# A change to a kernel

A Trainium2 kernel in Tile for eight cores. Each change is traced through the code before it is run; then its result is given, and at the end why.

## The inputs

From the reference program:

~~~python
D_MODEL = 1024
BATCH = 1
SEQ = 512
DEPTH = 2
D_MIX = D_MODEL
D_A = D_MIX // 2
N_HEADS_A = 8
HEAD_DIM_A = D_A // N_HEADS_A
CHUNK = 128
D_B = D_MIX - D_A
N_GROUPS_B = 8
HYENA_ORDER = 2
N_PROJ_B = HYENA_ORDER + 1
SHORT_K = 3
IN_COLS = 2 * D_A + N_PROJ_B * D_B
FILTER_EMB = 33
FILTER_BANDS = (FILTER_EMB - 1) // 2
FILTER_WIDTH = 64
FILTER_OUT_SCALE = 0.1
DECAY_TARGET = 1e-2
FAST_DECAY_PCT = 0.3
SLOW_DECAY_PCT = 1.5
MAX_DECAY = math.log(DECAY_TARGET) / FAST_DECAY_PCT
MIN_DECAY = math.log(DECAY_TARGET) / SLOW_DECAY_PCT
D_FF = 2816
HALF_STEP = 0.5
RMS_EPS = 1e-6
LN_EPS = 1e-5
kernel_name = 'hybrid_gmlp_hyena_macaron_encoder'
_drawn_inputs = setup_float32
def setup_float32(seed: int = 0) -> dict:
    key = jax.random.key(0)
    ks = iter(jax.random.split(key, 40))
    def nrm(shape, scale):
        return jax.random.normal(next(ks), shape, jnp.float32) * scale
    def gain(shape):
        return 1.0 + nrm(shape, 0.05)
    L = DEPTH
    return {
        'x': nrm((BATCH, SEQ, D_MODEL), 1.0),
        'ffn1_pre_g': gain((L, D_MODEL)),
        'ffn1_w_gate': nrm((L, D_MODEL, D_FF), D_MODEL ** -0.5),
        'ffn1_w_up': nrm((L, D_MODEL, D_FF), D_MODEL ** -0.5),
        'ffn1_w_down': nrm((L, D_FF, D_MODEL), D_FF ** -0.5),
        'ffn1_post_g': gain((L, D_MODEL)),
        'mix_pre_g': gain((L, D_MODEL)),
        'mix_w_in': nrm((L, D_MODEL, IN_COLS), D_MODEL ** -0.5),
        'gmlp_ln_g': gain((L, D_A)),
        'gmlp_ln_b': nrm((L, D_A), 0.02),
        'gmlp_w_s': nrm((L, N_HEADS_A, CHUNK, CHUNK), CHUNK ** -0.5),
        'gmlp_b_s': gain((L, N_HEADS_A, CHUNK)),
        'hy_conv_w': nrm((L, SHORT_K, N_PROJ_B * D_B), SHORT_K ** -0.5),
        'hy_conv_b': nrm((L, N_PROJ_B * D_B), 0.02),
        'hy_filt_w1': nrm((L, FILTER_EMB, FILTER_WIDTH), FILTER_EMB ** -0.5),
        'hy_filt_b1': nrm((L, FILTER_WIDTH), 0.1),
        'hy_filt_w2': nrm((L, FILTER_WIDTH, FILTER_WIDTH), FILTER_WIDTH ** -0.5),
        'hy_filt_b2': nrm((L, FILTER_WIDTH), 0.1),
        'hy_filt_w3': nrm((L, FILTER_WIDTH, FILTER_WIDTH), FILTER_WIDTH ** -0.5),
        'hy_filt_b3': nrm((L, FILTER_WIDTH), 0.1),
        'hy_filt_freq': gain((L, FILTER_WIDTH)),
        'hy_filt_w_out': nrm((L, FILTER_WIDTH, HYENA_ORDER * 2 * D_B), FILTER_OUT_SCALE * FILTER_WIDTH ** -0.5),
        'hy_skip': nrm((L, HYENA_ORDER, D_B), 0.5),
        'mix_w_out': nrm((L, D_MIX, D_MODEL), D_MIX ** -0.5),
        'mix_post_g': gain((L, D_MODEL)),
        'ffn2_pre_g': gain((L, D_MODEL)),
        'ffn2_w_gate': nrm((L, D_MODEL, D_FF), D_MODEL ** -0.5),
        'ffn2_w_up': nrm((L, D_MODEL, D_FF), D_MODEL ** -0.5),
        'ffn2_w_down': nrm((L, D_FF, D_MODEL), D_FF ** -0.5),
        'ffn2_post_g': gain((L, D_MODEL)),
    }
def setup_float32(seed=0):
    import zlib
    import numpy as np
    out = dict(_drawn_inputs(seed))
    spreads = {}
    factors = {'gmlp_ln_b': 4.33}
    for name, (base, spread) in spreads.items():
        noise = np.random.default_rng([zlib.crc32(name.encode()), seed]).standard_normal(out[name].shape)
        drawn = base * np.exp(spread * noise) if base else spread * noise
        out[name] = __import__('jax').numpy.asarray(drawn.astype(out[name].dtype))
    for name, factor in factors.items():
        out[name] = (out[name] * factor).astype(out[name].dtype)
    return out
def setup_inputs():
    return {k: jnp.asarray(v).astype(jnp.bfloat16) for k, v in setup_float32(0).items()}
~~~

## The kernel

This version passes the check below. Parts that the changes do not touch are left out, as marked.

~~~python
import math
import ml_dtypes
import numpy as np
import concourse.bass as bass
from concourse import mybir
BF = mybir.dt.bfloat16
F32 = mybir.dt.float32
ALU = mybir.AluOpType
ACTF = mybir.ActivationFunctionType
AX = mybir.AxisListType
GROUPS = [list(range(8))]
ALL8 = ("core_a", "core_b", "hbm")
L = 2
KM = [128, 128, 96]
TWO_PI = 2.0 * math.pi
MAGIC = 1.5 * 2.0**23
def input_shard_spec():
    col = (None, None, ALL8)
    return {
        "ffn1_w_gate": col, "ffn1_w_up": col, "ffn1_w_down": (None, ALL8, None),
        "ffn2_w_gate": col, "ffn2_w_up": col, "ffn2_w_down": (None, ALL8, None),
        "gmlp_ln_g": (None, ALL8), "gmlp_ln_b": (None, ALL8),
        "gmlp_w_s": (None, ALL8, None, None), "gmlp_b_s": (None, ALL8, None),
        "hy_skip": (None, None, ALL8),
    }
# ... lines 26 to 41 left out
        [np.eye(128).astype(bf).view(np.uint16), blk.astype(np.float32).view(np.uint16)], axis=1)
    mk = nc.inline_tensor
    return {
        "zT": mk(np.ascontiguousarray(z.T).astype(bf), name="c_zT"),
        "dec": mk(dec, name="c_dec"),
        "F": mk(fmat.astype(bf), name="c_F"),
        "FT": mk(np.ascontiguousarray(fmat.T).astype(bf), name="c_FT"),
        "c1": mk(c1.view(bf), name="c_c1"),
    }
def kq(j):
    return (j % 4) * 2 + j // 4
def weave(gen, points, hooks=None, finish=True):
    hooks = {} if hooks is None else hooks
    for i, p in enumerate(points):
        f = (lambda: next(gen, None)) if i + 1 < len(points) or not finish else (lambda: run(gen))
        hooks.setdefault(p, []).append(f)
    return hooks
def run(gen):
    for _ in gen:
        pass
class K:
    def __init__(self, tc, ins, outs):
        self.tc, self.nc, self.ins, self.out = tc, tc.nc, ins, outs[0]
        self.gates = {}
    def dep(self, later, earlier):
        self.tc.add_manual_dep(
            later.ins, earlier.ins.name,
            mybir.DependencyInfo(mybir.DependencyClass.Sync, mybir.DependencyReason.DATA),
            reason="pace",
        )
    def mm_tile(self, shape, dt=F32):
        return self.ps.tile(shape, dt, tag="mm", bufs=4, name="mmps")
    def warm(self, n, tag="wm"):
        ps = self.ps.tile([128, 512], F32, tag=tag, bufs=4 if tag == "mm" else 1, name="wm")
        for _ in range(n):
            self.nc.tensor.matmul(ps[:], lhsT=self.zeros[:, 0:128], rhs=self.zeros[:], start=True, stop=True)
    def load(self, dst, src, after=None):
        d = self.nc.sync.dma_start(out=dst, in_=src)
        if after is not None:
            self.dep(d, after)
        return d
    def table(self, func):
        t = self.sm.tile([128, 1], F32, tag="tab", bufs=1, name="tab")
        self.nc.scalar.activation(out=t[:], in_=self.mhalf, func=func)
    def ffn_weights(self, pre, l):
        p = self.wp
        wg = p.tile([128, 8, 352], BF, name=f"{pre}g{l}")
        wu = p.tile([128, 8, 352], BF, name=f"{pre}u{l}")
        wd = p.tile([128, 3, 1024], BF, name=f"{pre}d{l}")
        return wg, wu, wd
    def load_gu(self, pre, l, w, after=None, half=None, pieces=None):
        pieces = range(4) if half is None and pieces is None else pieces if half is None else (2 * half, 2 * half + 1)
        for i in pieces:
            k = i // 2 * 4
            dst, nm = ((w[0], "_w_gate"), (w[1], "_w_up"))[i % 2]
            src = self.ins[pre + nm][l].rearrange("(k p) n -> p k n", p=128)
            self.load(dst[:, k:k + 4, :], src[:, k:k + 4], after)
    def load_dn(self, pre, l, w, after=None):
        src = self.ins[pre + "_w_down"][l]
        self.load(w[2][:, 0:2, :], src[0:256, :].rearrange("(k p) n -> p k n", p=128), after)
        self.load(w[2][0:96, 2, :], src[256:352, :], after)
    def load_win(self, l, after=None):
        src = self.ins["mix_w_in"][l].rearrange("(k p) (b c) -> b p k c", p=128, c=512)
        for i, b in enumerate((2, 3, 0, 4, 1)):
            self.load(self.win[l][:, :, i], src[b][:, :, bass.ds(self.pid * 64, 64)], after)
    def load_wout(self, l, after=None):
        src = self.ins["mix_w_out"][l]
        self.load(self.wout[l][0:64, :], src[bass.ds(self.pid * 64, 64), :], after)
        self.load(self.wout[l][64:128, :], src[bass.ds(self.pid * 64 + 512, 64), :], after)
    def rsqrt(self, v, tag):
        r = self.sm.tile([128, 1], F32, tag=tag, bufs=2, name=tag)
        self.nc.gpsimd.tensor_tensor(out=r[:], in0=v, in1=self.mhalf, op=ALU.pow)
        return r
    def scaled(self, x, r2):
        h = self.sm.tile([128, 256], BF, tag="h", bufs=2, name="h")
        self.nc.vector.tensor_scalar(out=h[:], in0=x[:], scalar1=r2[:], scalar2=None, op0=ALU.mult)
        return h
    def send_h(self, half, h, pre_idx):
        nc, tc = self.nc, self.tc
        tp = [self.ps.tile([128, 128], BF, tag="bt", bufs=2, name="tp") for _ in range(2)]
        for u in range(2):
            nc.tensor.transpose(tp[u][:], h[:, u * 128:(u + 1) * 128], self.ident)
        hT = [self.sm.tile([128, 32, 4], BF, tag=f"hT{u}", bufs=2, name="hT") for u in range(2)]
        ev = self.ev[half]
        with tc.collective(replica_groups=GROUPS, shared_outs=[e[:] for e in ev], sems=2, stream=f"ag{half}") as cc:
            for u in range(2):
                g = self.cv[:, pre_idx * 8:(pre_idx + 1) * 8].rearrange("d (q u) -> d u q", u=2)[:, u, :]
                ev_done = nc.vector.tensor_tensor(
                    out=hT[u][:].rearrange("d x q -> d q x"), in0=tp[u][:].rearrange("d (q x) -> d q x", q=4),
                    in1=g.unsqueeze(2).broadcast_to([128, 4, 32]), op=ALU.mult,
                )
                n = cc.remote_dma_broadcast_einops(
                    ev[u][:], hT[u][:].rearrange("d x q -> d (x q)"), remote_sem=cc.sems[u], repeat="R p f -> S p R f")
            for u in range(2):
                cc.wait_inc(cc.sems[u], n, acquire=[ev[u][:]])
        return ev_done
    def norm_local(self, half):
        nc = self.nc
        xt, h0 = self.xt[half], self.h0[half]
        p = self.sm.tile([128, 2, 2], F32, tag="np", bufs=2, name="np")
        dg = []
        for t in range(2):
            for c in range(2):
                xs = xt[:, t, c * 512:(c + 1) * 512]
                acc = p[:, t, c:c + 1]
                if c == 1:
                    junk = self.sm.tile([128, 512], F32, tag="fa", bufs=1, name="fa")
                    nc.vector.scalar_tensor_tensor(out=junk[:], in0=xs, scalar=1.0 / 1024, in1=xs, op0=ALU.mult,
                                                   op1=ALU.mult, accum_out=acc)
                else:
                    junk = self.sm.tile([128, 512], BF, tag="junkN", bufs=2, name="junkN")
                    nc.scalar.activation(out=junk[:], in_=xs, func=ACTF.Square, scale=1.0 / 32, accum_out=acc)
        yield
        for t in range(2):
            v = self.sm.tile([128, 1], F32, tag="nv", bufs=2, name="nv")
            nc.vector.tensor_scalar(out=v[:], in0=p[:, t, 0:1], scalar1=p[:, t, 1:2], scalar2=1e-6,
                                    op0=ALU.add, op1=ALU.add)
            dg.append(self.rsqrt(v[:], "nr"))
        yield
        for t in range(2):
            d = self.sm.tile([128, 128], BF, tag="nd", bufs=2, name="nd")
            nc.vector.tensor_scalar(out=d[:], in0=self.ident, scalar1=dg[t][:], scalar2=None, op0=ALU.mult)
            dg[t] = d
        yield
        for t in range(2):
            ts = slice(t * 128, (t + 1) * 128)
            for g in range(2):
                ps = self.mm_tile([128, 4, 128])
                for i in range(4):
                    b = g * 4 + i
                    nc.tensor.matmul(ps[:, i, :], lhsT=xt[:, t, b * 128:(b + 1) * 128], rhs=dg[t][:], start=True, stop=True)
                if g == 0 or half == 1:
                    gs = slice(g * 4, g * 4 + 4)
                    nc.vector.tensor_tensor(out=h0[:, gs, ts], in0=ps[:],
                                            in1=self.cv[:, gs].unsqueeze(2).broadcast_to([128, 4, 128]), op=ALU.mult)
                else:
                    for i in range(4):
                        nc.scalar.activation(out=h0[:, 4 + i, ts], in_=ps[:, i, :], func=ACTF.Copy,
                                             scale=self.cv[:, 4 + i:5 + i])
            yield
    def own_norm(self):
        nc = self.nc
        st = self.sm.tile([128, 2], F32, tag="st0", bufs=1, name="st0")
        for half in range(2):
            nc.vector.tensor_copy(self.x[half][:], self.xb[half][:])
            junk = self.sm.tile([128, 256], BF, tag="junkA2", bufs=2, name="junkA2")
            nc.scalar.activation(out=junk[:], in_=self.xb[half][:], func=ACTF.Square, accum_out=st[:, half:half + 1])
        yield
        pm = self.ps.tile([128, 4], F32, tag="bt", bufs=2, name="pm")
        nc.tensor.matmul(pm[:, 0:2], lhsT=self.blk, rhs=st[:], start=True, stop=True)
        for half in range(2):
            nc.vector.tensor_scalar(out=self.msx[half][:], in0=pm[:, half:half + 1], scalar1=1e-6, scalar2=None, op0=ALU.add)
    def exchange(self, half, part):
        tc = self.tc
        rv = self.rv[half]
        with tc.collective(replica_groups=GROUPS, shared_outs=[r[:] for r in rv], sems=2, stream=f"rs{half}") as cc:
            for c in range(2):
                n = cc.remote_dma_broadcast_einops(
                    rv[c][:], part[c][:].rearrange("p q t n -> p (q t) n"), remote_sem=cc.sems[c],
                    rearrange="R (S p) f n -> S (f p) R n")
            for c in range(2):
                cc.wait_inc(cc.sems[c], n, acquire=[rv[c][:]])
    def sum_pe(self, rv, tag):
        s = self.mm_tile([128, 128]) if tag == "mm" else self.ps.tile([128, 128], F32, tag="bs", bufs=1, name="s")
        for r in range(8):
            self.summed = self.nc.tensor.matmul(s[:], lhsT=self.ident, rhs=rv[:, r, :], start=(r == 0), stop=(r == 7))
        return s
    def boundary(self, half, kind, l, pre_idx, fast=False, defer=False, late=True):
        nc = self.nc
        scale = 1.0 if kind == 1 else 0.5
        rv, x = self.rv[half], self.x[half]
        st = self.st[half]
        sx = self.sm.tile([128, 2, 2], F32, tag="sx", bufs=2, name="sx")
        sg = self.sm.tile([128, 256], F32, tag="sg", bufs=2, name="sg")
        junk = lambda t, dt: self.sm.tile([128, 128], dt, tag=t, bufs=2, name=t)
        cs = [slice(0, 128), slice(128, 256)]
        def square(c, s):
            nc.scalar.activation(out=junk("junkA", BF)[:], in_=s[:], func=ACTF.Square, accum_out=st[:, c:c + 1])
        def gained(c, s):
            nc.vector.scalar_tensor_tensor(out=sg[:, cs[c]], in0=s[:], scalar=scale, in1=self.post[kind][:, l, cs[c]],
                                           op0=ALU.mult, op1=ALU.mult)
        def cross(c):
            if pre_idx is not None:
                nc.scalar.activation(out=junk("junkA", BF)[:], in_=sg[:, cs[c]], func=ACTF.Square,
                                     accum_out=sx[:, 1, c:c + 1])
                nc.vector.scalar_tensor_tensor(out=junk("junkV", F32)[:], in0=sg[:, cs[c]], scalar=2.0, in1=x[:, cs[c]],
                                               op0=ALU.mult, op1=ALU.mult, accum_out=sx[:, 0, c:c + 1])
        if fast:
            s0 = self.sum_pe(rv[0], "mm")
            square(0, s0)
            gained(0, s0)
            yield
            s1 = self.sum_pe(rv[1], "bs")
            square(1, s1)
            gained(1, s1)
            cross(0)
            cross(1)
        else:
            s0 = self.sm.tile([128, 128], F32, tag="trs", bufs=2, name="trs")
            nc.vector.tensor_reduce(out=s0[:], in_=rv[0][:].rearrange("p r n -> p n r"), axis=AX.X, op=ALU.add)
            square(0, s0)
            gained(0, s0)
            cross(0)
            yield
            s1 = self.sum_pe(rv[1], "bs")
            square(1, s1)
            gained(1, s1)
            cross(1)
        yield
        pm = self.ps.tile([128, 4], F32, tag="bt", bufs=2, name="pm")
        nc.tensor.matmul(pm[:, 0:3], lhsT=self.blk, rhs=st[:], start=True, stop=True)
        v1 = self.sm.tile([128, 1], F32, tag="v1", bufs=2, name="v1")
        nc.vector.tensor_reduce(out=v1[:], in_=pm[:, 0:3], axis=AX.X, op=ALU.add)
        r = self.rsqrt(v1[:], "r1")
        if pre_idx is None:
            yield
            xo = self.sm.tile([128, 256], BF, tag="h", bufs=2, name="xo")
            nc.vector.scalar_tensor_tensor(out=xo[:], in0=sg[:], scalar=r[:], in1=x[:], op0=ALU.mult, op1=ALU.add)
            self.send_out(half, xo)
            return
        if not defer:
            yield
        pm2 = self.ps.tile([128, 4], F32, tag="bt", bufs=2, name="pm2")
        nc.tensor.matmul(pm2[:], lhsT=self.blk, rhs=sx[:].rearrange("p k c -> p (k c)"), start=True, stop=True)
        cx = self.sm.tile([128, 2], F32, tag="cx", bufs=2, name="cx")
        nc.vector.tensor_reduce(out=cx[:], in_=pm2[:].rearrange("p (k c) -> p k c", k=2), axis=AX.X, op=ALU.add)
        if defer:
            yield
            yield from self.send_unscaled(half, pre_idx, sg, r, cx)
            return
        t1 = self.sm.tile([128, 1], F32, tag="t1", bufs=2, name="t1")
        nc.vector.tensor_scalar(out=t1[:], in0=cx[:, 1:2], scalar1=r[:], scalar2=cx[:, 0:1], op0=ALU.mult, op1=ALU.add)
        v2 = self.sm.tile([128, 1], F32, tag="v2", bufs=2, name="v2")
        nc.vector.tensor_scalar(out=v2[:], in0=t1[:], scalar1=r[:], scalar2=self.msx[half][:], op0=ALU.mult, op1=ALU.add)
        r2 = self.rsqrt(v2[:], "r2")
        nc.vector.scalar_tensor_tensor(out=x[:], in0=sg[:], scalar=r[:], in1=x[:], op0=ALU.mult, op1=ALU.add)
        nc.gpsimd.tensor_copy(self.msx[half][:], v2[:])
        yield
        h = self.scaled(x, r2)
        if late:
            yield
        self.hT_done = self.send_h(half, h, pre_idx)
    def send_unscaled(self, half, pre_idx, sg, r, cx):
        nc, tc = self.nc, self.tc
        x = self.x[half]
        h = self.sm.tile([128, 256], BF, tag="h", bufs=2, name="h")
        for u in range(2):
            c = slice(u * 128, u * 128 + 128)
            nc.vector.scalar_tensor_tensor(out=h[:, c], in0=sg[:, c], scalar=r[:], in1=x[:, c], op0=ALU.mult, op1=ALU.add)
        self.hT_done = self.send_h(half, h, pre_idx)
        yield
        t1 = self.sm.tile([128, 1], F32, tag="t1", bufs=2, name="t1")
        nc.vector.tensor_scalar(out=t1[:], in0=cx[:, 1:2], scalar1=r[:], scalar2=cx[:, 0:1], op0=ALU.mult, op1=ALU.add)
        v2 = self.sm.tile([128, 1], F32, tag="v2", bufs=2, name="v2")
        nc.vector.tensor_scalar(out=v2[:], in0=t1[:], scalar1=r[:], scalar2=self.msx[half][:], op0=ALU.mult, op1=ALU.add)
        r2 = self.rsqrt(v2[:], "r2")
        nc.vector.scalar_tensor_tensor(out=x[:], in0=sg[:], scalar=r[:], in1=x[:], op0=ALU.mult, op1=ALU.add)
        d2 = self.sm.tile([32, 32], F32, tag="d2", bufs=2, name="d2")
        nc.gpsimd.tensor_scalar(out=d2[:], in0=self.ident[0:32, 0:32], scalar1=r2[0:32], scalar2=None, op0=ALU.mult)
        nc.gpsimd.tensor_copy(self.msx[half][:], v2[:])
        yield
        pr = self.mm_tile([128, 32])
        nc.tensor.matmul(pr[:], lhsT=self.ones32[:], rhs=d2[:], start=True, stop=True)
        mine = self.sm.tile([128, 32], F32, tag="rmine", bufs=2, name="rmine")
        nc.scalar.copy(out=mine[:], in_=pr[:])
        R = self.R
        with tc.collective(replica_groups=GROUPS, shared_outs=[R[:]], sems=1, stream=f"st{half}") as cc:
            n = cc.remote_dma_broadcast_einops(R[:], mine[:], remote_sem=cc.sems[0], repeat="R p f -> S p R f")
            cc.wait_inc(cc.sems[0], n, acquire=[R[:]])
    def send_out(self, half, xo):
        tc, nc = self.tc, self.nc
        ev = self.xt[half][:].rearrange("p t (r n) -> p (t r) n", r=4)
        with tc.collective(replica_groups=GROUPS, shared_outs=[ev], sems=1, stream=f"ag{half}") as cc:
            n = cc.remote_dma_broadcast_einops(ev, xo[:], remote_sem=cc.sems[0], repeat="R p f -> S p R f")
            cc.wait_inc(cc.sems[0], n, acquire=[ev])
    def store_out(self, half, after=None):
        nc, ev = self.nc, self.xt[half][:].rearrange("p t (r n) -> p (t r) n", r=4)
        dst = self.out[0, half * 256:(half + 1) * 256, :].rearrange("(r s) (q n) -> q s r n", r=8, q=4)
        for q in range(4):
            eng = nc.sync if q % 2 == 0 or half == 0 else nc.scalar
            d = eng.dma_start(out=dst[q], in_=ev[q * 32:q * 32 + 32])
            if after is not None:
                self.dep(d, after)
    def tok(self, half, j):
        return self.ev[half][j // 4][:].rearrange("p r (x q) -> p (r x) q", q=4)[:, :, j % 4]
    def hview(self, half, j, first):
        src = self.h0[half][:, j, :] if first else self.tok(half, j)
        return src.rearrange("p (r t x) -> p t r x", r=8, t=2)
    def ffn_half(self, w, half, kind, l, hooks, R=None):
        nc = self.nc
        wg, wu, wd = w
# ... lines 333 to 336 left out
        aT = self.sm.tile([128, 3, 256], BF, tag=f"aT{half}", bufs=1, name="aT")
        point = 0
        def at():
            nonlocal point
            self.last = mm
            for f in hooks.get(point, ()):
                f()
            point += 1
        for m in range(3):
            M = KM[m]
            for i, wt in enumerate((wg, wu)):
# ... lines 348 to 355 left out
                if i == 0:
                    sil = self.sm.tile([128, 256], BF, tag="sil", bufs=3, name="sil")
                    pre = ps
                    if R is not None:
                        pre = self.sm.tile([128, 256], F32, tag="gpre", bufs=2, name="gpre")
# ... lines 361 to 370 left out
        def down(ps, k, i, qs):
            K = KM[k]
            nc.tensor.matmul(ps, lhsT=aT[:K, k, (i % 2) * 128:(i % 2) * 128 + 128], rhs=self.cols(wd[:K, k, :], i // 2)[:, qs],
                             start=(k == 0), stop=(k == 2))
# ... lines 375 to 396 left out
    def part_tiles(self, half):
        return [self.sm.tile([128, 4, 2, 128], BF, tag=f"part{half}{c}", bufs=1, name="part") for c in range(2)]
    def cols(self, w, c):
        return w.rearrange("k (q c n) -> k c q n", q=4, c=2)[:, c]
    def put_part(self, part, ps, i, act=(0,)):
        o = part[i // 2][:, :, i % 2, :]
        src = ps[:].rearrange("p (a n) -> p a n", a=4)
        if i in act:
            self.nc.scalar.copy(out=o, in_=src)
        else:
            self.nc.vector.tensor_copy(o, src)
    def in_a(self, l, half):
        nc, w = self.nc, self.win[l]
        ps = self.mm_tile([128, 256])
        for j in range(8):
            nc.tensor.matmul(ps[:], lhsT=w[:, kq(j), 0:2, :],
                             rhs=self.tok(half, j), start=(j == 0), stop=(j == 7))
        nc.vector.tensor_copy(self.p01[:, 1 + half * 256:1 + (half + 1) * 256], ps[:])
    def in_v(self, l, half):
        nc, w = self.nc, self.win[l]
        ps = self.mm_tile([128, 2, 64])
        for t in range(2):
            for j in range(8):
                nc.tensor.matmul(ps[:, t, :], lhsT=self.tok(half, j)[:, t * 128:(t + 1) * 128],
                                 rhs=w[:, kq(j), 4, :], start=(j == 0), stop=(j == 7))
        return ps
    def gelu_v(self, half, ps):
        self.nc.scalar.activation(out=self.vg[half][:], in_=ps[:], func=ACTF.Gelu)
    def stats_v(self, half):
        nc, tc = self.nc, self.tc
        vg = self.vg[half]
        vst = self.sm.tile([128, 4], F32, tag=f"vst{half}", bufs=1, name="vst")
        nc.vector.tensor_reduce(out=vst[:, 0:2], in_=vg[:], axis=AX.X, op=ALU.add)
        sq = self.sm.tile([128, 2, 64], F32, tag="vsq", bufs=2, name="vsq")
        nc.vector.tensor_tensor(out=sq[:], in0=vg[:], in1=vg[:], op=ALU.mult)
        nc.vector.tensor_reduce(out=vst[:, 2:4], in_=sq[:], axis=AX.X, op=ALU.add)
        va = self.vall[half]
        with tc.collective(replica_groups=GROUPS, shared_outs=[va[:]], sems=1, stream=f"st{half}") as cc:
            n = cc.remote_dma_broadcast_einops(va[:], vst[:], remote_sem=cc.sems[0], repeat="R p f -> S p R f")
            cc.wait_inc(cc.sems[0], n, acquire=[va[:]])
    def in_b(self, l, half):
        nc, w = self.nc, self.win[l]
        ps = self.mm_tile([128, 256])
        for j in range(8):
            mm = nc.tensor.matmul(ps[:], lhsT=w[:, kq(j), 2:4, :],
                                  rhs=self.tok(half, j), start=(j == 0), stop=(j == 7))
        nc.scalar.copy(out=self.p2[64:128, 1 + half * 256:1 + (half + 1) * 256], in_=ps[64:128, :])
        nc.scalar.activation(out=self.ug[:, half * 256:(half + 1) * 256], in_=ps[0:64, :], func=ACTF.Gelu)
        self.gates[("in", l, half)] = mm
    def conv01(self, l, lo, hi):
        nc = self.nc
        ps = self.mm_tile([128, hi - lo, 128])
        for n in range(lo, hi):
            for k in range(3):
                nc.tensor.matmul(ps[:, n - lo, :], lhsT=self.p01[:, n * 128 + k:n * 128 + k + 128],
                                 rhs=self.dg[:, l * 3 + k, :], start=(k == 0), stop=(k == 2))
        for c in (slice(0, 64), slice(64, 128)):
            nc.vector.tensor_tensor(out=self.zc[:, lo:hi, c], in0=ps[:, :, c],
                                    in1=self.cb[:, l:l + 1, c].broadcast_to([128, hi - lo, 64]), op=ALU.add)
    def conv2(self, l, half):
        nc = self.nc
        hs = slice(64, 128)
        lo, hi = (0, 255) if half == 0 else (255, 512)
        ps = self.mm_tile([128, 512])
        for k in range(3):
            nc.tensor.matmul(ps[:, 0:hi - lo], lhsT=self.dg[hs, 6 + l * 3 + k, :], rhs=self.p2[hs, lo + k:hi + k],
                             start=(k == 0), stop=(k == 2))
        nc.scalar.activation(out=self.p2c[hs, lo:hi], in_=ps[hs, 0:hi - lo], func=ACTF.Identity,
                             bias=self.cv[hs, 60 + l:61 + l])
    def gmlp_norm(self, half):
        nc = self.nc
        tl = lambda n, w: self.sm.tile([128, w], F32, tag=n, bufs=2, name=n)
# ... lines 469 to 481 left out
        vn = self.sm.tile([128, 2, 64], BF, tag="vn", bufs=2, name="vn")
# ... lines 483 to 486 left out
    def gmlp_mix(self, l, half, vn):
        nc = self.nc
        ps = self.mm_tile([128, 2, 128])
        for t in range(2):
            nc.tensor.matmul(ps[0:64, t, :], lhsT=vn[:, t, :], rhs=self.wsT[:, l, :], start=True, stop=True)
        return ps
    def gmlp_gate(self, l, half, ps):
        nc = self.nc
        tg = self.sm.tile([64, 2, 128], F32, tag="tg", bufs=2, name="tg")
        nc.vector.scalar_tensor_tensor(
            out=tg[:], in0=ps[0:64], scalar=self.cv[0:64, 60 + l:61 + l],
            in1=self.E[:, l, :].unsqueeze(1).broadcast_to([64, 2, 128]), op0=ALU.mult, op1=ALU.add)
        nc.vector.tensor_tensor(out=self.ym_view(half, slice(0, 64)),
                                in0=tg[:].rearrange("p n (r t x) -> p (n r) t x", t=2, x=16),
                                in1=self.ug[:, half * 256:(half + 1) * 256].rearrange("p (r t x) -> p r t x", t=2, x=16),
                                op=ALU.mult)
    def ym_view(self, half, rows):
        return self.ym[rows, half].rearrange("c t (r x) -> c r t x", r=8)
    def spectrum_mul(self, l, o, z, fill=None):
        nc = self.nc
        Us = []
        for g in range(2):
            U = self.mm_tile([128, 2, 2, 64])
# ... lines 510 to 517 left out
        for g in range(2):
            Ub = self.sm.tile([128, 2, 2, 64], BF, tag="hU", bufs=2, name="hU")
# ... lines 520 to 524 left out
        for g in range(2):
            Ub = Ubs[g]
            A = self.sm.tile([128, 2, 2, 64], BF, tag="hA", bufs=2, name="hA")
            B = self.sm.tile([128, 2, 2, 64], BF, tag="hB", bufs=2, name="hB")
            Y = self.sm.tile([128, 2, 2, 64], BF, tag=f"hY{g}", bufs=2, name="hY")
# ... lines 530 to 536 left out
    def hyena1(self, l, fill, late):
# ... lines 538 to 544 left out
        z1 = self.sm.tile([128, 4, 64], BF, tag="z1", bufs=1, name="z1")
# ... lines 546 to 569 left out
        for half in range(2):
            self.gate2(half, y2)
    def gate2(self, half, y2):
        c = slice(half * 256, half * 256 + 256)
        self.nc.vector.tensor_tensor(out=self.ym_view(half, slice(64, 128)),
                                     in0=y2[half][64:128, :].rearrange("p (r t x) -> p r t x", t=2, x=16),
                                     in1=self.p2c[64:128, c].rearrange("p (r t x) -> p r t x", t=2, x=16), op=ALU.mult)
    def out_proj(self, l, half):
        nc = self.nc
        part = self.part_tiles(half)
        for i in range(4):
            ps = self.mm_tile([128, 512])
            nc.tensor.matmul(ps[:], lhsT=self.ym[:, half, i % 2, :], rhs=self.cols(self.wout[l][:], i // 2),
                             start=True, stop=True)
            self.put_part(part, ps, i, (0, 2))
        self.exchange(half, part)
    def filters(self):
# ... lines 587 to 589 left out
        for i in range(3):
            ps = self.ps.tile([128, 512], F32, tag="wm", bufs=1, name="fps")
            nc.tensor.matmul(ps[:], lhsT=lhs, rhs=h[:], start=True, stop=True)
            a = self.sm.tile([128, 512], F32, tag="fa", bufs=1, name="fa")
            nc.scalar.activation(out=a[:], in_=ps[:], func=ACTF.Identity, scale=self.fq[:], bias=self.fb[:, i:i + 1])
            yield
            k = self.sm.tile([128, 512], F32, tag="fk", bufs=1, name="fk")
            nc.vector.tensor_scalar(out=k[:], in0=a[:], scalar1=MAGIC, scalar2=MAGIC, op0=ALU.add, op1=ALU.subtract)
            nc.gpsimd.tensor_tensor(out=a[:], in0=a[:], in1=k[:], op=ALU.subtract)
            yield
            h = self.sm.tile([128, 512], BF, tag="fh", bufs=2, name="fh")
            nc.scalar.activation(out=h[:], in_=a[:], func=ACTF.Sin, scale=6.283185)
            if i < 2:
                lhs = self.fwb[:, i, :]
            self.fh = h
            yield
    def prep_taps(self):
        nc = self.nc
        self.fwp = self.cp.tile([128, 2, 2, 2, 64], BF, name="fwp")
        w = self.fwo[:].rearrange("r (o d) c -> r d o c", d=2)
        for k, j, sign in ((0, 0, 1.0), (0, 1, 1.0), (1, 0, 1.0), (1, 1, -1.0)):
            d = nc.gpsimd.tensor_scalar(out=self.fwp[:, k, j], in0=w[:, k], scalar1=sign, scalar2=None, op0=ALU.mult)
            self.dep(d, self.last)
    def taps(self, l, split=False):
# ... lines 614 to 616 left out
        sd = self.sm.tile([128, 4, 2, 2, 64], BF, tag="fs", bufs=2, name="fs")
        flat = lambda t: t.rearrange("r j o c -> r (j o c)")
        pss = []
        for n2 in range(2):
            ps = self.ps.tile([128, 2, 2, 2, 64], F32, tag="wm", bufs=1, name="tapps") if n2 == 0 or not split else \
# ... lines 622 to 627 left out
            if split:
                pss.append(ps)
                yield
            else:
                self.taps_out(l, sd, n2, ps)
                yield
        if split:
            self.taps_out(l, sd, 1, pss[1])
            yield
            self.taps_out(l, sd, 0, pss[0])
        self.tap = sd
    def taps_out(self, l, sd, n2, ps):
# ... lines 640 to 645 left out
        if n2 == 0:
            lag0 = self.sm.tile([1, 2, 64], F32, tag="lag0", bufs=1, name="lag0")
# ... lines 648 to 652 left out
    def spectrum(self, l):
        nc = self.nc
        sd = self.tap
        for c, dst in enumerate((self.Kr[l], self.Ki[l])):
            ps = self.mm_tile([128, 4, 2, 64])
            for j in range(4):
                for n in range(4):
                    nc.tensor.matmul(ps[:, j].rearrange("p o c -> p (o c)"),
                                     lhsT=self.F[:, n, (c * 4 + j) * 128:(c * 4 + j + 1) * 128],
                                     rhs=sd[:, n, c].rearrange("p o c -> p (o c)"), start=(n == 0), stop=(n == 3))
                if j == 1:
                    yield
            nc.scalar.mul(out=dst[:], in_=ps[:].rearrange("p j o c -> p o j c"), mul=1.0 / 512)
            yield
    def setup_first(self, C, w):
        nc, ins = self.nc, self.ins
        cp = self.cp
        self.xt = [cp.tile([128, 2, 1024], BF, name=f"xt{h}") for h in range(2)]
        self.h0 = [cp.tile([128, 8, 256], BF, name=f"h0{h}") for h in range(2)]
        def load_x(half, t):
            r = half * 256 + t * 128
            self.load(self.xt[half][:, t, :], ins["x"][0, r:r + 128, :])
        self.mhalf4 = cp.tile([128, 4], F32, name="mhalf4")
        nc.gpsimd.memset(self.mhalf4[:], -0.5)
        self.mhalf = self.mhalf4[:, 0:1]
        c1 = cp.tile([128, 384], BF, name="c1")
        V1 = cp.tile([16, 128], BF, name="V1")
# ... lines 680 to 688 left out
        self.zeros = cp.tile([128, 512], BF, name="zeros")
        nc.gpsimd.memset(self.zeros[:], 0.0)
        self.zT = cp.tile([33, 512], BF, name="zT")
        nc.gpsimd.dma_start(out=self.zT[:], in_=C["zT"][:, :])
        fw1 = cp.tile([33, 2, 64], BF, name="fw1")
# ... lines 694 to 697 left out
        self.xb = [cp.tile([128, 256], BF, name=f"xb{h}") for h in range(2)]
        self.x = [cp.tile([128, 256], F32, name=f"x{h}") for h in range(2)]
        self.msx = [cp.tile([128, 1], F32, name=f"msx{h}") for h in range(2)]
# ... lines 701 to 704 left out
        self.cv = cp.tile([128, 128], F32, name="cv")
        psv = self.ps.tile([128, 128], BF, tag="bt", bufs=2, name="psv")
# ... lines 707 to 710 left out
        for half in range(2):
            self.st.append(cp.tile([128, 3], F32, name=f"st{half}"))
            nc.gpsimd.memset(self.st[half][:, 2:3], 256e-6)
        run(first)
    def load_own(self):
        for half in range(2):
            src = self.ins["x"][0, half * 256:(half + 1) * 256, :].rearrange("(r s) (q n) -> r q s n", r=8, q=4)
            self.load(self.xb[half][:], src[bass.ds(self.pid, 1)].rearrange("r q s n -> (r q) s n"))
    def loads_mid(self, C, after, dn):
# ... lines 720 to 722 left out
        def ld(dst, src):
            nonlocal n
            self.load(dst, src, after)
            n += 1
            if n == 4:
                self.load_gu("ffn1", 0, self.w0, pieces=(1, 3))
# ... lines 729 to 731 left out
        VR = self.VR = cp.tile([64, 128], BF, name="VR")
        nc.gpsimd.memset(VR[:], 0.0)
        self.post = {}
        def post(kind, nm):
            t = cp.tile([128, 2, 256], BF, name="post_" + nm)
            for l in range(2):
                ld(t[:, l, :], ins[nm][l].rearrange("(q n) -> q n", q=4).unsqueeze(1).broadcast_to([4, 32, 256]))
            self.post[kind] = t
        for i, nm in enumerate(("hy_filt_b1", "hy_filt_b2", "hy_filt_b3", "hy_filt_freq")):
            ld(VR[46 + i:47 + i, :], ins[nm].rearrange("l w -> (l w)").unsqueeze(0))
        ld(VR[0:16, :], ins["mix_pre_g"].rearrange("l (k p) -> (l k) p", p=128))
        ld(VR[16:32, :], ins["ffn2_pre_g"].rearrange("l (k p) -> (l k) p", p=128))
        ld(VR[32:38, :].rearrange("r (b c) -> r b c", b=2), cw[:, 0:2, P64])
        ld(VR[38:44, 64:128], cw[:, 2, P64])
        ld(VR[44:46, 64:128], cbv[:, 2, P64])
        ld(VR[44:46, 0:64], ins["gmlp_ln_g"][:, :])
        self.load_late()
        self.fwr = cp.tile([128, 2, 64], BF, name="fwr")
        for i, nm in enumerate(("hy_filt_w2", "hy_filt_w3")):
            ld(self.fwr[:, i, :], ins[nm].rearrange("l w v -> (l w) v"))
        dn()
        self.load_own()
        post(0, "ffn1_post_g")
        self.fwo = cp.tile([128, 4, 64], BF, name="fwo")
        ld(self.fwo[:], ins["hy_filt_w_out"].rearrange("l w (a c) -> (l w) a c", c=512)[:, :, P64])
        self.dec = cp.tile([128, 4, 64], F32, name="dec")
        ld(self.dec[:], C["dec"][:, P64].rearrange("(n p) c -> p n c", p=128))
        self.skip = cp.tile([1, 2, 2, 64], BF, name="skip")
        ld(self.skip[:], ins["hy_skip"][:, :, :].unsqueeze(0))
        for kind, nm in ((1, "mix_post_g"), (2, "ffn2_post_g")):
            post(kind, nm)
        self.cb = cp.tile([128, 2, 128], BF, name="cb")
        for l in range(2):
            ld(self.cb[:, l, :].rearrange("p (b c) -> p b c", b=2), cbv[l, 0:2, P64].partition_broadcast(128))
        self.lnb = cp.tile([128, 2, 64], BF, name="lnb")
        ld(self.lnb[:], ins["gmlp_ln_b"][:, :].partition_broadcast(128))
        self.ws = cp.tile([128, 2, 128], BF, name="ws")
        ld(self.ws[:], ins["gmlp_w_s"][:, 0].rearrange("l m c -> m l c"))
        self.bs = cp.tile([1, 2, 128], BF, name="bs")
        ld(self.bs[:], ins["gmlp_b_s"].rearrange("l h m -> h l m"))
    def prep_cols(self):
        nc, cp = self.nc, self.cp
        psv = self.ps.tile([128, 128], BF, tag="bt", bufs=2, name="psv")
        nc.tensor.transpose(psv[:, 0:64], self.VR[:], self.ident[0:64, 0:64])
        nc.vector.tensor_copy(self.cv[:, 16:80], psv[:, 0:64])
        self.fq = cp.tile([128, 1], F32, name="fq")
        nc.vector.tensor_scalar(out=self.fq[:], in0=self.cv[:, 65:66], scalar1=1.0 / TWO_PI, scalar2=None, op0=ALU.mult)
        self.fb = cp.tile([128, 3], F32, name="fb")
        nc.vector.tensor_scalar(out=self.fb[:], in0=self.cv[:, 62:65], scalar1=self.fq[:], scalar2=None, op0=ALU.mult)
        self.fwb = cp.tile([128, 2, 128], BF, name="fwb")
        nc.gpsimd.memset(self.fwb[:], 0.0)
    def prep_fwb(self):
        nc = self.nc
        for l in range(2):
            c = slice(l * 64, l * 64 + 64)
            nc.vector.tensor_copy(self.fwb[c, :, c], self.fwr[c])
    def prep_diag(self, l, part):
        for k in range(3):
            i = part * 6 + l * 3 + k
            eng = self.nc.vector if l == 0 else self.nc.gpsimd
            d = eng.tensor_scalar(out=self.dg[:, i, :], in0=self.ident, scalar1=self.cv[:, 48 + i:49 + i],
                                  scalar2=None, op0=ALU.mult)
            if l:
                self.dep(d, self.last)
    def prep_mix(self):
        nc, cp = self.nc, self.cp
        self.wsT = cp.tile([128, 2, 128], BF, name="wsT")
        pst = self.ps.tile([128, 2, 128], BF, tag="wm", bufs=1, name="pst")
        for l in range(2):
            nc.tensor.transpose(pst[:, l, :], self.ws[:, l, :], self.ident)
        nc.vector.tensor_copy(self.wsT[:], pst[:])
        ones = cp.tile([1, 64], BF, name="ones")
        nc.gpsimd.memset(ones[:], 1.0)
        yield
        self.E = cp.tile([64, 2, 128], F32, name="E")
        pse = self.ps.tile([64, 2, 128], F32, tag="wm", bufs=1, name="pse")
        for l in range(2):
            nc.tensor.matmul(pse[:, l, :], lhsT=self.lnb[:, l, :], rhs=self.wsT[:, l, :], start=True, stop=False)
            nc.tensor.matmul(pse[:, l, :], lhsT=ones[:], rhs=self.bs[:, l, :], start=False, stop=True)
        nc.vector.tensor_copy(self.E[:], pse[:])
    def load_rows(self, dst, src, after):
        n = dst.shape[1]
        for k in range(0, n, n // 2):
            self.load(dst[:, k:k + n // 2], src[k * 128:(k + n // 2) * 128, :].rearrange("(k p) f -> p k f", p=128), after)
    def build(self):
        nc, tc, ins = self.nc, self.tc, self.ins
        C = _constants(nc)
        E = mybir.EngineType
        with tc.sbuf_pool(name="wp", bufs=1) as self.wp, tc.sbuf_pool(name="cp", bufs=1) as self.cp, \
                tc.sbuf_pool(name="sm", bufs=1) as self.sm, tc.psum_pool(name="ps", bufs=1) as self.ps, \
                tc.manual_schedule(engines={E.PE, E.Activation, E.DVE}):
            cp = self.cp
            W = {}
            for l in range(2):
                for pre in ("ffn1", "ffn2"):
                    W[pre, l] = W[pre, 0] if pre == "ffn1" and l else self.ffn_weights(pre, l)
            self.win = [self.wp.tile([128, 8, 5, 64], BF, name=f"win{l}") for l in range(2)]
            self.wout = [self.wp.tile([128, 1024], BF, name=f"wout{l}") for l in range(2)]
            self.F = self.wp.tile([128, 4, 1024], BF, name="F")
            self.FT = self.wp.tile([128, 8, 512], BF, name="FT")
            self.Kr = [self.wp.tile([128, 2, 4, 64], BF, name=f"Kr{l}") for l in range(2)]
            self.Ki = [self.wp.tile([128, 2, 4, 64], BF, name=f"Ki{l}") for l in range(2)]
            self.ev = [[cp.tile([128, 8, 128], BF, name=f"ev{h}{u}") for u in range(2)] for h in range(2)]
            self.rv = [[cp.tile([128, 8, 128], BF, name=f"rv{h}{c}") for c in range(2)] for h in range(2)]
            self.p01 = cp.tile([128, 514], BF, name="p01")
            self.p2 = cp.tile([128, 514], BF, name="p2")
            self.p2c = cp.tile([128, 512], BF, name="p2c")
            self.ug = cp.tile([64, 512], BF, name="ug")
            self.vg = [cp.tile([128, 2, 64], F32, name=f"vg{h}") for h in range(2)]
            self.R = cp.tile([128, 8, 32], F32, name="R")
            self.ones32 = cp.tile([32, 128], F32, name="ones32")
            nc.gpsimd.memset(self.ones32[:], 1.0)
            self.vall = [cp.tile([128, 8, 4], F32, name=f"vall{h}") for h in range(2)]
            self.zc = cp.tile([128, 4, 128], BF, name="zc")
            self.ym = cp.tile([128, 2, 2, 128], BF, name="ym")
            self.dg = cp.tile([128, 12, 128], BF, name="dg")
            self.w0 = W["ffn1", 0]
            self.setup_first(C, W["ffn1", 0])
            self.loads_mid(C, None, lambda: self.load_dn("ffn1", 0, W["ffn1", 0]))
            for t in (self.p01, self.p2):
                nc.gpsimd.memset(t[:, 0:1], 0.0)
                nc.gpsimd.memset(t[:, 513:514], 0.0)
            BP = (2, 4, 7, 8, 12, 13)
            for l in range(2):
                w = W["ffn1", l]
                mid = (lambda: self.load_win(l, self.last), lambda: self.load_wout(l, self.last))
                add = lambda hooks, p, *f: hooks.setdefault(p, []).extend(f)
                diag = [lambda q=q, l=l: self.prep_diag(l, q) for q in range(2)]
                if l == 0:
                    tp = self.taps(l)
                if l == 0:
                    hooks = {6: [self.prep_cols], 9: [self.prep_fwb]}
                    flt = self.filters()
                    weave(self.norm_local(1), (6, 8, 10, 11, 12), hooks)
                    step = lambda: next(flt, None)
                    for p in (7, 8, 12, 13, 14, 16):
                        add(hooks, p, step)
                else:
                    hooks = weave(self.boundary(1, 2, 0, 1), BP, {2: [mid[0]], 9: [mid[1]]})
                    add(hooks, 3, lambda: self.prep_diag(1, 1))
                part = self.ffn_half(w, 0, 0, l, hooks)
                self.exchange(0, part)
                hooks = weave(self.boundary(0, 0, l, 2 + l), BP)
                if l == 0:
                    add(hooks, 3, mid[0])
                    add(hooks, 6, lambda: self.load_rows(self.F, C["F"], self.last))
                    add(hooks, 0, self.prep_taps)
                    for p in (2, 4, 6):
                        add(hooks, p, step)
                    weave(self.own_norm(), (0, 2), hooks)
                    weave(self.prep_mix(), (5, 13), hooks)
                    add(hooks, 3, diag[0])
                    add(hooks, 5, diag[1])
                    weave(tp, (8, 11), hooks)
                else:
                    pass
                add(hooks, 9, lambda: self.table(ACTF.Gelu))
                part = self.ffn_half(w, 1, 0, l, hooks)
                self.exchange(1, part)
                bn = self.boundary(1, 0, l, 2 + l, fast=True, late=False)
                sp = self.spectrum(l)
                self.in_a(l, 0)
                next(bn)
                next(sp)
                next(bn)
                if l == 0:
                    self.load_wout(l, self.summed)
                    self.load_rows(self.FT, C["FT"], self.summed)
                next(bn)
                ps = self.in_v(l, 0)
                next(bn)
                self.gelu_v(0, ps)
                self.in_b(l, 0)
                run(bn)
                self.stats_v(0)
                w = W["ffn2", l]
                self.load_gu("ffn2", l, w, after=self.hT_done, pieces=(0,))
                self.conv01(l, 0, 1)
                run(sp)
                self.in_a(l, 1)
                ps = self.in_v(l, 1)
                self.gelu_v(1, ps)
                vn = [self.gmlp_norm(0)]
                self.conv01(l, 1, 4)
                self.stats_v(1)
                def fill1():
                    self.in_b(l, 1)
                    self.conv2(l, 0)
                    g = self.gates["in", l, 1]
                    self.load_gu("ffn2", l, w, after=g, pieces=(1, 2, 3))
                    self.load_dn("ffn2", l, w, after=g)
                self.hyena1(l, fill1, (lambda: vn.append(self.gmlp_norm(1)),
                                       lambda: self.gmlp_gate(l, 0, self.gmlp_mix(l, 0, vn[0]))))
                mx = []
                def fill2():
                    self.conv2(l, 1)
                    mx.append(self.gmlp_mix(l, 1, vn[1]))
                    self.warm(4)
                self.hyena2(l, fill2, lambda: self.gmlp_gate(l, 1, mx[0]))
                self.table(ACTF.Silu)
                self.out_proj(l, 0)
                self.out_proj(l, 1)
                bn = self.boundary(0, 1, l, 4 + l, fast=True, defer=True)
                bb = self.boundary(1, 1, l, 4 + l, fast=True)
                fill = (lambda n: next(tp)) if l == 0 else self.warm
                if l == 0:
                    tp = self.taps(1, split=True)
                self.warm(1)
                next(bn)
                next(bn)
                fill(2)
                next(bn)
                fill(2)
                if l:
                    self.warm(2, "mm")
                next(bn)
                next(bn)
                next(bb)
                next(bb)
                self.warm(3, "wm" if l else "mm")
                hooks = {0: [lambda: next(bb), lambda: run(bn)]}
                if l == 0:
                    add(hooks, 0, lambda: next(tp))
                weave(bb, (0, 5, 9), hooks)
                if l == 0:
                    add(hooks, 1, lambda: self.load_gu("ffn1", 1, W["ffn1", 1], self.last, half=0))
                    add(hooks, 2, lambda: run(tp))
                part = self.ffn_half(w, 0, 2, l, hooks, self.R)
                self.exchange(0, part)
                hooks = weave(self.boundary(0, 2, l, 1 if l == 0 else None), BP if l == 0 else (3, 5, 7, 8))
                if l == 0:
                    add(hooks, 2, lambda: self.load_gu("ffn1", 1, W["ffn1", 1], self.last, half=1))
                    add(hooks, 3, lambda: self.prep_diag(1, 0))
                    add(hooks, 4, lambda: self.load_dn("ffn1", 1, W["ffn1", 1], self.last))
                part = self.ffn_half(w, 1, 2, l, hooks)
                self.exchange(1, part)
            bn = self.boundary(1, 2, 1, None, fast=True)
            next(bn)
            next(bn)
            self.store_out(0, self.summed)
            run(bn)
            self.store_out(1)
def kernel(tc, ins, outs):
    K(tc, ins, outs).build()
~~~

## The check

Each version is built for the chip and then run in the instruction-level simulator with its race detector on. The run must end, and the outputs must be finite and agree with the reference within bounds. A version can fail by a data race, a semaphore race, a deadlock, NaN or inf, wrong values, a read of memory that it has not written, or a refusal by the build. The simulator fills memory that was never written with NaN and refuses most reads of bytes that still belong to an earlier tile. Tile gives a tile its slot at its first write; tiles of one tag take their slots in the order in which the code first writes them, while other ready work may be reordered; a deadlock over slots is found when the kernel is built.

## Change 1, to the kernel above

~~~diff
--- before.py
+++ after.py
@@ -876,18 +876,20 @@
                     add(hooks, 3, mid[0])
                     add(hooks, 6, lambda: self.load_rows(self.F, C["F"], self.last))
                     add(hooks, 0, self.prep_taps)
-                    for p in (2, 4, 6):
+                    hooks[2].insert(0, step)
+                    for p in (3, 5):
                         add(hooks, p, step)
-                    weave(self.own_norm(), (0, 2), hooks)
+                    weave(self.own_norm(), (4, 7), hooks)
                     weave(self.prep_mix(), (5, 13), hooks)
-                    add(hooks, 3, diag[0])
-                    add(hooks, 5, diag[1])
                     weave(tp, (8, 11), hooks)
                 else:
                     pass
                 add(hooks, 9, lambda: self.table(ACTF.Gelu))
                 part = self.ffn_half(w, 1, 0, l, hooks)
                 self.exchange(1, part)
+                if l == 0:
+                    for q in range(2):
+                        diag[q]()
                 bn = self.boundary(1, 0, l, 2 + l, fast=True, late=False)
                 sp = self.spectrum(l)
                 self.in_a(l, 0)
~~~

### Trace

1. The hunk, in order:
   - `for p in (2, 4, 6)` becomes `hooks[2].insert(0, step)` plus `for p in (3, 5)`. This moves the last three filter steps (tags `wm`, `fa`, `fk`, `fh`).
   - `weave(self.own_norm(), (0, 2), hooks)` becomes `(4, 7)`. It touches `xb`, `x`, `st0`, `msx` and a `bt` bank.
   - `add(hooks, 3, diag[0])` and `add(hooks, 5, diag[1])` go. For layer 0 the two calls run after `self.exchange(1, part)` and write `dg`.

2. Filter steps. `filters` yields three times per layer, over three layers. In half 0 `step` is hooked at 7, 8, 12, 13, 14, 16, which is six trips. The remaining trips, 7 to 9, are the `fps`/`a` stage, the `k` stage and the `Sin` stage, now at 2, 3 and 5. `hooks[2]` exists, because the boundary was woven over `BP = (2, 4, 7, 8, 12, 13)` just before, so `insert(0, ...)` meets a list. Is `self.fh` ready before the taps? They are woven at (8, 11), after 5. The `wm` slot: `fps` is read by the activation of trip 7 at point 2, before `pst` takes the slot at 5. At point 5 `step` was added before `prep_mix`, so its order is settled. The bodies of `filters` and `taps` are partly left out, but the stages moved are printed.

3. The diagonals. `prep_diag(0, q)` writes `dg[:, 0:3]` and `dg[:, 6:9]` with `eng = self.nc.vector`, from `ident` and `cv[:, 48+i]`. The first reader is `rhs=self.dg[:, l * 3 + k, :]` in `conv01(l, 0, 1)`, issued after `stats_v(0)`; `conv2` comes later still. The new calls stand before both, and `cv[:, 16:80]` was written by `prep_cols` at point 6 of half 0. The operands are SBUF tiles, with an F32 [P, 1] scalar. This part closes.

4. `own_norm` at (4, 7). Its first trip runs `nc.vector.tensor_copy(self.x[half][:], self.xb[half][:])` for both halves, and the squares into `st0`. Its second trip writes `msx`. Who reads `msx` first? `boundary(0, 0, 0, 2)` is not fast and not deferred, so its trips are:
   - point 2: `s0`, `square(0)`, `gained(0)`, `cross(0)`;
   - point 4: `s1`, `square(1)`, `gained(1)`, `cross(1)`;
   - point 7: `pm`, `v1`, `r`;
   - point 8: `pm2`, `cx`, `t1`, `v2`, and the update of `x`;
   - point 12: `scaled`;
   - point 13: `send_h`.

   `msx` is read in `v2` at point 8, after the write at 7. The `bt` tiles at 7 are the boundary's `pm`, then `own_norm`'s `pm`, two slots; `pm2` at 8 takes the slot of the first, which `v1` has read. That closes.

5. Who reads `x` first? The question is whether the boundary needs it before point 4. `cross(c)` runs because `pre_idx` is 2, and it issues `in0=sg[:, cs[c]], scalar=2.0, in1=x[:, cs[c]]` on VectorE. At point 2, `cross(0)` reads `x[0][:, 0:128]`. At point 4 the boundary trip was hooked first, so `cross(1)` reads `x[0][:, 128:256]`, and only after that does `own_norm`'s trip copy `xb` into `x[0]`. In the old order that copy stood at point 0, ahead of both reads.

6. Could another write of `x[0]` come earlier? `x` is declared as `cp.tile([128, 256], F32, name=f"x{h}")` in `setup_first`. `load_own` loads `xb`, not `x`. Half 0 of layer 0 hooks only `norm_local(1)`, `prep_cols`, `prep_fwb` and the filter steps, and none of these writes `x`. The other printed writers are the boundary's own update at point 8 and `send_unscaled`, in the later boundary. Lines 701 to 704 are left out and not guessed at; the copy in `own_norm` is the printed initialiser.

7. Could the scheduler lift the copy above the reads? The context uses `tc.manual_schedule(engines={E.PE, E.Activation, E.DVE})`, and both copy and read are `nc.vector` instructions; the traced order places the reads first. Dependencies are traced in code order as well, so the later copy is a write after a read and must wait for `cross`. The reads therefore precede the first write on every schedule. `x[0]` has no data at that time, and a tile has no slot before its first write.

8. Consequence if it ran on: `accum_out=sx[:, 0, c:c + 1]` would collect unwritten bytes, pass through `pm2`, `cx`, `t1` and `v2` into `r2`, and reach `msx` and every later norm of half 0. For half 1, `x[1]` is first read by the boundary after `ffn_half(w, 1, 0, ...)`, when the copy is done, so only half 0 is affected.

9. Weighing. The filter steps, the diagonals and `msx` close. The certain fault, met first, is the read of `x[0]` in `cross(0)` at point 2, two points before `own_norm` writes it. The expected outcome is a failure on a read of a never-written tile, before any NaN could be seen in an output.

Verdict before the run: it reads memory that it has not written, or goes out of bounds (chance of passing: 3 in 100).

### Result

The version read memory that it had not written, or went out of bounds.

~~~text
concourse.bass_interp.WorkerFailure: Worker process crashed during simulation: 1 (exit code 1), 2 (exit code 1), 4 (exit code 1), 5 (exit code 1), 8 (exit code 1)
Worker 1 raised RuntimeError: Attempt to read data for sbuf tensor x0_175 (id: 59) accessed memory that's uninitialized
(The other workers' errors are in this exception's `raised`, and on stderr.)
~~~

## Trying a fix

Step 5 found it: the message's `x0_175` is `x[0]`, read by `cross(0)` at point 2, while `(4, 7)` puts its first copy at 4. The copy must precede point 2; point 1 supplies that and keeps it later than the original point 0.

~~~diff
--- before.py
+++ after.py
@@ -880,5 +880,5 @@
                     for p in (3, 5):
                         add(hooks, p, step)
-                    weave(self.own_norm(), (4, 7), hooks)
+                    weave(self.own_norm(), (1, 7), hooks)
                     weave(self.prep_mix(), (5, 13), hooks)
                     weave(tp, (8, 11), hooks)
~~~

At point 1 both halves of `x` are copied from `xb`, before `cross(0)` at 2 and `cross(1)` at 4. `msx` is still written at 7, before `v2` at 8, and the two `bt` slots suffice there. `st0` merely lives longer, in its own slot. The moved filter steps and diagonals precede their printed readers. A fault in left-out lines, hidden so far by the early stop, is the remaining risk and looks small. Chance of passing: 93 in 100.

The patched version passed the check.

The run confirms the order: with `(1, 7)` the version passes, though the patched version was not run on a chip. It cures the fault and gives up part of the change, the delay of the copies and squares from 1 to 4; within `own_norm` only the `msx` segment keeps the point that change 1 gave it, while the filter steps and the diagonals stay where the change put them. "The copy must precede point 2" is too strict: ahead of `cross(0)` within point 2 would do. No other printed place needs mending.

## Why change 1 failed

The deciding rule is the checker's: an SBUF tile never written may as a rule not be read by a VectorE instruction. In the passing kernel `weave(self.own_norm(), (0, 2), hooks)` put the copy at point 0, ahead of every boundary trip.

By the code a chip is harmed too: whatever bytes lay there would enter `sx`, then `cx`, `v2` and `r2`. Not run on a chip.

The trace in hindsight. The forecast was right, and by the right cause. Step 5 decided it. Recounted, the six boundary trips fall at 2, 4, 7, 8, 12, 13 and nine filter trips divide into six and three, as stated. One clause is false: step 8's "so only half 0 is affected" holds for the reads of `x` alone. The wrong `h` of half 0 enters `p01`, and `conv01(l, 1, 4)` at `n = 2`, `k = 0` reads column 256 of `p01`, which `in_a(l, 0)` wrote, so half 1 would be harmed too. The verdict does not rest on that clause. Step 6 rested on lines 701 to 704, left out, holding no writer of `x`; the message bears that out. Step 7 left open whether the build would object to a tile read before its first write; it did not, and the simulator raised the error. The closings on the filter steps, the diagonals and `msx` at 7 are supported by the patched version, which keeps those moves together and passes; none was tested alone.

To carry over. When a generator is woven to later hook points, list every tile that each moved segment is the first to write, and find the first reader of it in the other hooks and in the code around them, counting hook order within one point.
